# A change to a kernel

A Trainium2 kernel in raw Bass. Each change is traced through the code before it is run; then its result is given, and at the end why.

## The inputs

From the reference program:

~~~python
D_MODEL = 2048
BATCH = 1
SEQ = 256
DEPTH = 2
PLE_DIM = 256
N_EVEN = (DEPTH + 1) // 2
N_ODD = DEPTH // 2
CHUNK = 64
CONV_W = 4
EPS = 1e-6
A_DK = 128
A_WIDTH = D_MODEL // 2
A_HEADS = A_WIDTH // A_DK
A_DV = A_WIDTH // A_HEADS
A_QK = A_HEADS * A_DK
B_WIDTH = D_MODEL // 2
B_BLOCK = 128
B_BLOCKS = B_WIDTH // B_BLOCK
LRU_C = 8.0
C_DK = 128
C_DV = 256
C_WIDTH = D_MODEL
C_HEADS = C_WIDTH // C_DV
C_QK = C_HEADS * C_DK
EVEN_IN = 2 * A_QK + 2 * A_WIDTH + 2 * B_WIDTH
EVEN_MIX = A_WIDTH + B_WIDTH
ODD_IN = 2 * C_QK + 3 * C_WIDTH + 2 * C_HEADS
ODD_MIX = C_WIDTH
N_EVEN_2 = (DEPTH + 1) // 2
N_ODD_2 = DEPTH // 2
N_MEM = 256
ROPE_THETA = 500000.0
ROT_FRAC = 4
Q_BLOCK = 128
MLA_HEADS = 8
MLA_Q_RANK = 512
MLA_KV_RANK = 256
MLA_NOPE = 128
MLA_ROPE = 64
MLA_V = 128
MOBA_HEADS = 8
MOBA_DH = 128
MOBA_BLOCK = 256
MOBA_TOPK = 3
MOBA_QCHUNK = 32
SWA_HEADS = 16
SWA_KV_HEADS = 2
SWA_DH = 64
SWA_WINDOW = 128
DIL_HEADS = 6
DIL_DH = 128
MEM_HEADS = 4
MEM_DH = 128
def setup_inputs(seed=0):
    out = dict(first_inputs(seed))
    for name, value in second_inputs(seed + 1).items():
        if name != "x":
            out[name + "_2"] = value
    return out
def setup_inputs(seed=0):
    import zlib
    import numpy as np
    out = dict(_drawn_inputs(seed))
    spreads = {}
    factors = {'e_norm': 4.604,
     'a_lb_logits': 8.0,
     'a_norm': 7.356,
     'b_conv_b': 3.951,
     'b_b_r': 8.0,
     'b_b_i': 8.0,
     'o_norm': 5.548,
     'c_conv_b': 8.0,
     'c_b_i': 8.0,
     'c_norm': 8.0,
     'ple_norm': 4.487,
     'ev_norm_g_2': 8.0,
     'ev_q_norm_g_2': 8.0,
     'ev_kv_norm_g_2': 8.0,
     'ev_mem_norm_g_2': 8.0,
     'od_norm_g_2': 8.0,
     'od_sinks_2': 48.776,
     'od_mem_norm_g_2': 8.0,
     'final_norm_g_2': 7.852}
    for name, (base, spread) in spreads.items():
        noise = np.random.default_rng([zlib.crc32(name.encode()), seed]).standard_normal(out[name].shape)
        drawn = base * np.exp(spread * noise) if base else spread * noise
        out[name] = __import__('jax').numpy.asarray(drawn.astype(out[name].dtype))
    for name, factor in factors.items():
        out[name] = (out[name] * factor).astype(out[name].dtype)
    return out
~~~

## The kernel

This version passes the check below. Parts that the changes do not touch are left out, as marked.

~~~python
import numpy as np
T = 256
P = 128
D = 2048
KD = D // P
EPS = 1e-6
SLOTS = 4
CELLS_MAX = 4
NEG = -1.0e30
def stage_table():
    return [
        ("ein", "xa", 16, 12, 2),
        ("ein_zx", "xa", 16, 8, 2),
        ("ein_zb", "xa", 16, 4, 2),
        ("ple0", "xs", 2, 8, 2),
        ("eout", "xb", 16, 8, 2),
# ... lines 17 to 23 stand in the diff
        ("gate1", "xb", 16, 8, 2),
        ("evc", "xa", 16, 3, 2),
        ("evkpe", "xa", 16, 1, 1),
        ("evmem", "xb", 16, 4, 2),
        ("uq", "xs", 4, 6, 2),
        ("ukv", "xs", 2, 8, 2),
        ("evgate_a", "xa", 16, 4, 2),
        ("evmoba", "xa", 16, 14, 2),
        ("evgate_b", "xa", 16, 6, 2),
        ("evout", "xb", 20, 8, 2),
        ("odin", "xa", 16, 16, 2),
        ("odmem", "xb", 16, 4, 2),
        ("odgate", "xa", 16, 9, 2),
        ("odout", "xb", 18, 8, 2),
    ]
def unit_cells(blocks, nb):
    n = 2 if blocks < 16 else 8 if blocks == 16 else 10
    small, more = divmod(blocks, n)
    out, k = [], 0
    for q in range(n):
        m = small + (q < more)
        out.append([(kk, b) for kk in range(k, k + m) for b in range(nb)])
        k += m
# ... lines 47 to 54 stand in the diff
    out, unit0, pair0 = {}, 0, 0
    for row in stage_table():
        s = Stage(row, unit0, pair0)
        out[s.name] = s
        unit0 += s.pairs * s.upp
        pair0 += s.pairs
    return out
# ... lines 62 to 74 left out
def build(nc, A, out):
# ... lines 76 to 81 left out
    ADD, SUB, MUL, MAX = ALU.add, ALU.subtract, ALU.mult, ALU.max
    ds = bass.ds
    ST = stages()
    ctx = ExitStack()
    with ctx:
        def sb(name, shape, dt=F32):
            return ctx.enter_context(nc.sbuf_tensor(name, shape, dt))
        def sem(name):
            return ctx.enter_context(nc.semaphore(name))
        with nc.sbuf_tensor("oa", [P, 32, T], F32) as oa:
            pass
        xa = sb("xa", [P, 16, 2 * T], F32R)
        with nc.sbuf_tensor("ob", [P, 40, T], F32) as ob:
            pass
        xb = sb("xb", [P, 20, 2 * T], F32R)
        xs = sb("xs", [P, 6, 2 * T], F32R)
        h = sb("h", [P, KD, T])
        w = sb("w", [P, 44, T])
        raw = sb("raw", [P, SLOTS, CELLS_MAX * P])
        w_hi = sb("w_hi", [P, SLOTS, CELLS_MAX * P], F32R)
        w_lo = sb("w_lo", [P, SLOTS, CELLS_MAX * P], F32R)
        gs = sb("gs", [P, 2, 2, T])
        tb = sb("tb", [P, 2, T])
        sq = sb("sq", [P, 2, 2, T])
        sq_sum, sq_next = sq[:, 0, :, :], sq[:, 1, :, :]
# ... lines 107 to 112 stand in the diff
        cols = sb("cols", [P, NCOLS])
        ident = sb("ident", [P, P])
        ones = sb("ones", [P, P])
        gsel = sb("gsel", [P, 2, P])
        masks = sb("masks", [P, 4, 2, T])
        rope = sb("rope", [P, 2, 2, T])
        rot = sb("rot", [P, 2, P])
        lvl = sb("lvl", [P, 8, P], U8)
        ps = ctx.enter_context(nc.psum_tensor("ps", [P, 8, 512], F32))
        X = {"xa": xa, "xb": xb, "xs": xs}
        M_LSTM, M_CAUSAL, M_SWA, M_DIL = range(4)
        def col(name, n=None, at=0):
            c = COL_AT[name]
            return cols[:, c:c + dict(COLS)[name]] if n is None else cols[:, ds(c + at, n)]
        def wide(ap, n):
            return ap.unsqueeze(2).to_broadcast([P, n, T])
        def along(ap, n):
            return ap.unsqueeze(1).to_broadcast([P, n, T])
        x_loaded = [sem(f"x_loaded{i}") for i in range(4)]
        cols_loaded, consts_loaded = sem("cols_loaded"), sem("consts_loaded")
        unit_loaded = [sem(f"unit_loaded{i}") for i in range(SLOTS)]
        act_rounded, lo_ready, unit_used = sem("act_rounded"), sem("lo_ready"), sem("unit_used")
        pair_out = sem("pair_out")
# ... lines 136 to 141 stand in the diff
        out_stored = sem("out_stored")
        h_ready = sem("h_ready")
        par_in, par_exp, par_done = sem("par_in"), sem("par_exp"), sem("par_done")
        hg_sig, hg_q, hg_logf, hg_qk = sem("hg_sig"), sem("hg_q"), sem("hg_logf"), sem("hg_qk")
        hg_diff, hg_exp, hg_lv_in, hg_lv_out, hg_masked = (
            sem("hg_diff"), sem("hg_exp"), sem("hg_lv_in"), sem("hg_lv_out"), sem("hg_masked"))
        v_turned, v_copied = sem("v_turned"), sem("v_copied")
        hg_o, hg_ocopied = sem("hg_o"), sem("hg_ocopied")
        hn_sums, hn_var, hn_std, hn_gate = sem("hn_sums"), sem("hn_var"), sem("hn_std"), sem("hn_gate")
        lr_conv, lr_w, lr_pre, lr_act, lr_th, lr_fix, lr_root = (
            sem("lr_conv"), sem("lr_w"), sem("lr_pre"), sem("lr_act"), sem("lr_th"), sem("lr_fix"), sem("lr_root"))
        y_gate, y_done = sem("y_gate"), sem("y_done")
        g_sig = sem("g_sig")
        cv_pre, cv_sig, cv_done = sem("cv_pre"), sem("cv_sig"), sem("cv_done")
        mg_in, mg_exp, mg_lf, mg_g, mg_gcols, mg_max = (
            sem("mg_in"), sem("mg_exp"), sem("mg_lf"), sem("mg_g"), sem("mg_gcols"), sem("mg_max"))
        ml_s, ml_mask, ml_e, ml_p, ml_o, ml_den, ml_h, ml_sums, ml_var, ml_std = (
            sem("ml_s"), sem("ml_mask"), sem("ml_e"), sem("ml_p"), sem("ml_o"), sem("ml_den"), sem("ml_h"),
            sem("ml_sums"), sem("ml_var"), sem("ml_std"))
        ml_sq = sem("ml_sq")
        rp_sums, rp_taken, rope_loaded = sem("rp_sums"), sem("rp_taken"), sem("rope_loaded")
        at_s, at_neg, at_e, at_p, at_turned, at_pt, at_o, at_done = (
            sem("at_s"), sem("at_neg"), sem("at_e"), sem("at_p"), sem("at_turned"), sem("at_pt"), sem("at_o"),
            sem("at_done"))
        XR, n = {}, 0
        for name, pairs in (("x", 8), ("p0", 1), ("y0", 8), ("h0", 8), ("h1", 8), ("p1", 1), ("y1", 8),
# ... lines 168 to 170 left out
            n += pairs
        NORMS, n, m = {}, 0, 0
        for name, squares, additions in (("x", 8, 1), ("mem", 8, 7), ("ple0", 2, 1), ("h1", 8, 7), ("ple1", 2, 1),
# ... lines 174 to 177 left out
        STORED = {name: st.pair0 for name, st in ST.items()}
        ZX_AT, ZX_END, n = {}, {}, 2 * ST["ein_zx"].upp
        for slot in range(18):
            units = [2, 3, 3, 3, 3, 3, 3, 2, 2][slot % 9]
# ... lines 182 to 187 left out
        ROOTS = {"x": 0, "mem": 1, "ple0": 2, "h1": 3, "ple1": 4, "first": 5, "x2": 6, "cq": 7, "ckv": 8, "x3": 9,
                 "last": 10}
        STREAM = {"mem": 0, "p0": 8, "p1": 9, "mem2": 10, "mem3": 18}
        class Steps:
            def __init__(self, eng, s):
                self.eng, self.s, self.n = eng, s, 0
            def post(self, ins):
                self.n = self.n + 1
                ins.then_inc(self.s, 1)
            def wait(self):
                self.eng.wait_ge(self.s, self.n)
            def __call__(self, ins):
                self.post(ins)
                self.wait()
        def pairs_loop(eng, count, body, first=0, steps=None, per=0):
            trips = (count - first) // 2
            if trips >= 2:
                n0 = steps.n if steps else 0
                with eng.Fori(0, trips) as i:
                    for k in range(2):
                        if steps:
                            steps.n = n0 + i * (2 * per) + k * per
                        body(i * 2 + (first + k), (first + k) % 2)
                if steps:
                    steps.n = n0 + trips * 2 * per
                first += 2 * trips
            for p in range(first, count):
                body(p, p % 2)
        def banks(st, par, nb=None):
            at = 2 * ((st.pair0 + par) % 2)
            return slice(at, at + (nb or st.nb))
        def square_sums(name):
            if name == "x" or name[:3] == "ple":
                return w[:, 0:2, :], 0
            return {"x2": (w[:, 40:42, :], 1), "ckv": (sq_next, 1)}.get(name, (sq_sum, 0))
# ... lines 223 to 229 stand in the diff
            def load(st):
                wd = A["w_" + st.name]
                def pair(p, par):
                    at = 0
                    for q in range(st.upp):
                        slot, n, unit, _ = unit_of(st, p, par, q)
                        if not (isinstance(p, int) and unit < SLOTS):
                            sp.wait_ge(lo_ready, unit - SLOTS + 1)
                        src = wd[p] if isinstance(p, int) else wd[ds(p, 1)].rearrange("o p c -> (o p) c")
                        sp.dma_start(raw[:, slot, 0:n], src[:, at:at + n]).then_inc(unit_loaded[slot], 16)
                        at += n
                if st.unit0 == 0:
                    pair(0, 0)
                pairs_loop(sp, st.pairs, pair, first=int(st.unit0 == 0))
# ... lines 244 to 250 left out
        def _(pool):
            def split(st):
                def pair(p, par):
                    for q in range(st.upp):
                        slot, n, unit, _ = unit_of(st, p, par, q)
                        pool.wait_ge(act_rounded, unit + 1)
                        nc.gpsimd.tensor_tensor(w_lo[:, slot, 0:n], raw[:, slot, 0:n],
                                                w_hi[:, slot, 0:n].bitcast(F32), SUB).then_inc(lo_ready, 1)
                pairs_loop(pool, st.pairs, pair)
# ... lines 260 to 262 left out
        def _(pe):
            mm = nc.tensor.matmul
            def product(st, p, par, new=None, units=None):
                x, x0 = X[st.x], 4 if st.name == "ukv" else 0
                pair = st.pair0 + p
                units = range(st.upp) if units is None else units
                if units[0] == 0 and not (isinstance(p, int) and pair < 2):
                    pe.wait_ge(pair_out, pair - 1)
                bank = banks(st, par).start
                for q in units:
                    cells, slot = st.units[q], (par * st.upp + q) % SLOTS
# ... lines 274 to 279 stand in the diff
                        mm(to, w_hi[:, slot, at], x[:, x0 + k, 0:T], start=(k == 0), stop=False)
                        mm(to, w_hi[:, slot, at], x[:, x0 + k, T:2 * T], start=False, stop=False)
                        ins = mm(to, w_lo[:, slot, at], x[:, x0 + k, 0:T], start=False, stop=(k == st.blocks - 1))
                    ins.then_inc(unit_used, 1)
            def products(name, first=0, count=None, new=None, behind=None, peel=1):
                st = ST[name]
                count = st.pairs if count is None else count
                def pair(p, par):
                    product(st, p, par, new if isinstance(p, int) and p == 0 else None)
                    if behind:
                        behind(p, par)
                for p in range(first, first + peel):
                    pair(p, p % 2)
                pairs_loop(pe, count, pair, first + peel)
            def sums(name):
                acc, half = square_sums(name)
                _, _, squares, additions = NORMS[name]
                if ROOTS[name] and not half:
                    pe.wait_ge(var_ready, ROOTS[name])
                pe.wait_ge(sq_ready, squares)
                pe.wait_ge(sq_added, additions)
                for b in range(2):
                    ins = mm(ps[:, 7, half * T:half * T + T], ones[:, :], acc[:, b, :], start=(b == 0), stop=(b == 1))
                ins.then_inc(sums_ready, 1)
            turned = [0]
            def turn_values(name_blocks, buf, after_stored):
                pe.wait_ge(pair_out, after_stored)
                for k in range(0, len(name_blocks), 2):
                    n = turned[0]
                    if n >= 2:
                        pe.wait_ge(v_copied, n - 1)
                    for j, bl in enumerate(name_blocks[k:k + 2]):
                        for tt in range(2):
                            ins = nc.tensor.transpose(ps[:, 4 + n % 2, (2 * j + tt) * P:(2 * j + tt + 1) * P],
                                                      buf[:, bl, tt * P:(tt + 1) * P], ident[:, :])
                    ins.then_inc(v_turned, 1)
                    turned[0] += 1
# ... lines 317 to 327 left out
            pe.wait_ge(v_copied, 4)
            for g in range(2):
# ... lines 330 to 356 left out
                for hd in range(4):
# ... lines 358 to 360 left out
                    mm(o[:, P:T], v[:, 0:P], a[:, 1024 + hd * P:1024 + hd * P + P], start=True, stop=False)
                    ins = mm(o[:, P:T], v[:, P:T], a[:, hd * T + P:hd * T + T], start=False, stop=True)
                ins.then_inc(hg_o, 1)
            product(zb, 0, 0, units=range(4))
            for hd in range(8):
# ... lines 366 to 368 left out
                ins = mm(ps[:, 4 + hd // 2, (hd % 2) * T:(hd % 2 + 1) * T], ones[:, :], ob[:, 16 + hd, :],
                         start=True, stop=True)
            ins.then_inc(hn_sums, 1)
            product(zb, 0, 0, units=range(4, 8))
            pe.wait_ge(lr_w, 32)
            pe.wait_ge(hn_var, 1)
            for n in range(8):
# ... lines 376 to 378 left out
                for j in range(2):
                    wt = (sm, pt)[j][:, :, :, :].rearrange("p a b c -> p (a b c)")
                    ins = mm(ps[:, 4 + n % 2, j * T:(j + 1) * T], wt[:, n * P:(n + 1) * P], ob[:, 8 + n, :],
                             start=True, stop=True)
                ins.then_inc(lr_pre, 1)
                product(zb, 1, 1, units=range(n, n + 1))
            product(zb, 2, 0)
            product(zb, 3, 1)
            def tail(l):
                products(f"ple{l}", new=f"p{l}")
                products("eout" if l == 0 else "oout", 0, 2, new=f"y{l}", peel=2)
                sums(f"ple{l}")
                products("eout" if l == 0 else "oout", 2, peel=0)
                products(f"gate{l}", new=f"h{2 * l}")
            tail(0)
            products("oqk", 0, 1, new="h1")
# ... lines 395 to 420 stand in the diff
            def ml_scores(hd):
                if hd:
                    pe.wait_ge(ml_p, hd)
                    pe.wait_ge(ml_den, hd)
                for kt in range(2):
                    mm(ps[:, 4, kt * T + kt * P:(kt + 1) * T], w[:, 8 + hd, kt * P:(kt + 1) * P], w[:, hd, kt * P:T],
                       start=True, stop=True)
                one_m = ident[:, hd:hd + 1].to_broadcast([P, P])
                one_b = ident[:, ROW_F + hd:ROW_F + hd + 1].to_broadcast([P, P])
                mm(ps[:, 5, 0:T], one_m, gm, start=True, stop=True)
                mm(ps[:, 5, T:2 * T], one_m, gm, start=True, stop=False)
                mm(ps[:, 5, T:2 * T], one_b, gb, start=False, stop=True).then_inc(ml_s, 1)
            for hd in range(8):
# ... lines 434 to 438 left out
                for eb in range(2):
                    for kt in range(2):
                        mm(ps[:, 6, eb * T + kt * P:(eb + 1) * T], w[:, 16 + 2 * hd + eb, kt * P:(kt + 1) * P],
# ... lines 442 to 444 left out
                for kt in range(2):
                    ins = mm(ps[:, 7, kt * P:T], ones[:, :], pt[:, 0, kt, kt * P:T], start=(kt == 0), stop=(kt == 1))
# ... lines 447 to 449 left out
                for eb in range(2):
                    ins = mm(ps[:, 7, T:2 * T], ones[:, :], pt[:, 1, eb, :], start=(eb == 0), stop=(eb == 1))
# ... lines 452 to 464 left out
            def rotate(n, par, kind, at, nb, after):
                pe.wait_ge(pair_out, after)
# ... lines 467 to 472 left out
            def mla_behind(p, par):
                if p == 0:
                    pe.wait_ge(var_ready, ROOTS["ckv"] + 1)
# ... lines 476 to 481 left out
            def scores(heads, memory_ready):
                for i, hd in enumerate(heads):
                    if hd["mask"] is None:
                        pe.wait_ge(pair_out, memory_ready)
# ... lines 486 to 527 left out
            pe.wait_ge(v_copied, turned[0])
            pe.wait_ge(pair_out, STORED["ukv"] + 8)
# ... lines 530 to 537 left out
            pe.wait_ge(v_copied, turned[0])
# ... lines 539 to 543 left out
            pe.wait_ge(var_ready, ROOTS["x3"] + 1)
# ... lines 545 to 556 left out
            pe.wait_ge(v_copied, turned[0])
# ... lines 558 to 561 left out
        def _(act):
# ... lines 563 to 574 left out
            def rounded(st, p, q, par=None):
                slot, n, unit, loads = unit_of(st, p, p % 2 if par is None else par, q)
                act.wait_ge(unit_loaded[slot], loads)
                if not (isinstance(p, int) and unit < SLOTS):
                    act.wait_ge(unit_used, unit - SLOTS + 1)
                af(w_hi[:, slot, 0:n], raw[:, slot, 0:n], ACT.Copy).then_inc(act_rounded, 1)
            def stage(name, first=0, count=None, peel=1, behind=None, done=0):
                st = ST[name]
                count = st.pairs if count is None else count
                def pair(p, par):
                    for q in range(st.upp):
                        if not (isinstance(p, int) and p * st.upp + q < done):
                            rounded(st, p, q, par)
                        if behind:
                            behind(p, par, q)
                for p in range(first, first + peel):
                    pair(p, p % 2)
                pairs_loop(act, count, pair, first + peel)
            def square(name, j, src, gain=None):
                added = NORMS[name][1]
                static = isinstance(j, int)
                if name == "ckv":
                    dst = sq_next
                    act.wait_ge(sq_added, added)
                elif static and j == 0:
                    dst = square_sums(name)[0]
                    if name != "x2":
                        act.wait_ge(var_ready, ROOTS[name])
                else:
                    dst = w[:, 42:44, :] if name == "x2" else sq_next
# ... lines 605 to 609 left out
                if gain is None:
                    af(dst, src, ACT.Square).then_inc(sq_ready, 1)
# ... lines 612 to 617 left out
            def square_h(name, update, j):
                if update in HR:
                    act.wait_ge(h_ready, j + (HR[update] + 1))
                else:
                    act.wait_ge(pair_out, j + (ST[update].pair0 + 1))
# ... lines 623 to 626 left out
            def root(name, which):
                act.wait_ge(var_ready, ROOTS[name] + 1)
                af(rs[:, which, :], tb[:, 0, :], ACT.Sqrt).then_inc(std_ready, 1)
            copied = [0]
            def copy_values(blocks, buf):
                for k in range(0, len(blocks), 2):
                    n = copied[0]
                    act.wait_ge(v_turned, n + 1)
                    nb = len(blocks[k:k + 2])
                    if nb == 2 and blocks[k + 1] != blocks[k] + 1:
                        for j in range(2):
                            ins = af(buf[:, blocks[k + j], :], ps[:, 4 + n % 2, j * T:(j + 1) * T], ACT.Copy)
                            if j == 0:
                                step.post(ins)
                    else:
                        ins = af(buf[:, blocks[k]:blocks[k] + nb, :].rearrange("p a b -> p (a b)"),
                                 ps[:, 4 + n % 2, 0:nb * T], ACT.Copy)
                    ins.then_inc(v_copied, 1)
                    copied[0] += 1
# ... lines 646 to 677 left out
            act.wait_ge(pair_out, STORED["ein"] + 12)
# ... lines 679 to 722 left out
            act.wait_ge(pair_out, STORED["ein_zx"] + 8)
# ... lines 724 to 756 left out
            def zb_behind(p, par, q):
                if p == 1 and q == 1:
                    act.wait_ge(pair_out, STORED["ein_zb"] + 4)
                    af(ob[:, 32:40, :], w[:, 24:32, :], ACT.Sigmoid).then_inc(lr_root, 1)
            def tail(l, norm, ple_behind=None):
                ple, so, sg = ST[f"ple{l}"], ST["eout" if l == 0 else "oout"], ST[f"gate{l}"]
                def ple_norm(p, par, q):
                    static = isinstance(p, int)
                    if static and p == 0 and q in (4, 6):
                        act.wait_ge(pair_out, ple.pair0 + ple.pairs)
                        k = 8 * (q // 6)
                        af(w[:, k:k + 8, :], w[:, 16 + k:24 + k, :], ACT.Square).then_inc(sq_ready, 1)
                    if static and p == 2 and q == 4:
                        root(ple.name, RS_PLE)
                def gate_norm(p, par, q):
                    if not (isinstance(p, int) and p == 0):
# ... lines 773 to 776 left out
                stage(ple.name, peel=2, behind=lambda p, par, q: (
                    ple_behind(p, par, q) if ple_behind and isinstance(p, int) else None))
                stage(so.name, behind=ple_norm, peel=3)
                stage(sg.name, behind=gate_norm, peel=3)
            def gate_sigmoid(sg, p, par):
                act.wait_ge(unit_used, p * sg.upp + (sg.unit0 + sg.upp))
                act.wait_ge(pair_out, p + sg.pair0)
                if not (isinstance(p, int) and p < 2):
                    act.wait_ge(h_ready, p + (HR[sg.name] - 1))
                af(gs[:, par, :, :], ps[:, banks(sg, par), 0:T], ACT.Sigmoid).then_inc(pair_out, 1)
            tail(0, "h1", zb_behind)
# ... lines 788 to 792 left out
            def oqk_behind(p, par, q):
                if isinstance(p, int):
                    end_of_gate(p, q, ST["gate0"], "h1")
                    if p == 1 and q == 4:
                        root("h1", RS_LAYER)
            def conv_sigmoid(p, par):
                act.wait_ge(cv_pre, p * 2 + 2)
                if not (isinstance(p, int) and p < 2):
# ... lines 801 to 824 stand in the diff
                for q in range(4 * (c % 2) + start, 4 * (c % 2) + end):
                    rounded(ogz, p, q)
            def head_gates(hd):
                act.wait_ge(pair_out, STORED["ogz"] + 2 * hd + 2)
                if hd:
                    act.wait_ge(x_ready, XR["y1"] + hd)
                af(w[:, 36:40, :], oa[:, 4 * hd:4 * hd + 4, :], ACT.Sigmoid).then_inc(y_gate, 1)
# ... lines 832 to 875 left out
            def rank_norms(p, par, q):
                if p == 1 and q in (4, 6):
                    j = q // 6
                    act.wait_ge(pair_out, STORED["evc"] + j + 1)
                    square("cq", j, w[:, 29 + 2 * j:31 + 2 * j, :])
                if p == 2 and q == 4:
                    act.wait_ge(pair_out, STORED["evc"] + 3)
# ... lines 883 to 916 left out
            def attend(couples, gate, a, then):
# ... lines 918 to 925 left out
                for c, heads in enumerate(couples):
                    p, _, last = gate_chunk(couples, c)
# ... lines 928 to 933 left out
                    if last == st.upp:
                        act.wait_ge(pair_out, st.pair0 + p + 1)
                        af(gs[:, (st.pair0 + p) % 2, :, :], tb[:, :, :], ACT.Sigmoid).then_inc(g_sig, 1)
# ... lines 937 to 946 left out
            def out_norm(st, norm):
                def behind(p, par, q):
# ... lines 949 to 975 left out
        def _(dve):
            step = Steps(dve, dve_step)
            tt, ts, stt, cp = (nc.vector.tensor_tensor, nc.vector.tensor_scalar, nc.vector.scalar_tensor_tensor,
                               nc.vector.tensor_copy)
            def split(src, gain, x, kt, count):
                if gain is not None:
                    step(tt(tb[:, :, :], src, wide(gain, 2), MUL))
                    src = tb[:, :, :]
                hi = x[:, ds(kt, 2), 0:T]
                step(cp(hi, src))
                tt(x[:, ds(kt, 2), T:2 * T], src, hi.bitcast(F32), SUB).then_inc(x_ready, 1)
                dve.wait_ge(x_ready, count)
            def sums_of(st, p, par):
                dve.wait_ge(unit_used, p * st.upp + (st.unit0 + st.upp))
                return ps[:, banks(st, par), 0:T]
            def take(st, p, par, dst, scale):
                tt(dst, sums_of(st, p, par), along(rs[:, scale, :], st.nb), MUL).then_inc(pair_out, 1)
            def store(name, buf, at, scale, first=0, count=None, adding=None, behind=0):
                st = ST[name]
                def pair(p, par):
                    dst = buf[:, ds(p * st.nb + at, st.nb), :]
                    take(st, p, par, dst, scale)
                    if adding:
                        add_squares(adding, p - behind)
                pairs_loop(dve, st.pairs if count is None else count, pair, first)
                dve.wait_ge(pair_out, STORED[name] + (st.pairs if count is None else count))
            def take_plain(st, p, par):
                cp(w[:, ds(p * 2 + 16, 2), :], sums_of(st, p, par)).then_inc(pair_out, 1)
                dve.wait_ge(pair_out, st.pair0 + p + 1)
            def take_ple(l, p):
                take_plain(ST[f"ple{l}"], p, p % 2)
            def root(name, which, width):
                half = square_sums(name)[1]
# ... lines 1009 to 1015 stand in the diff
                acc = square_sums(name)[0]
                dve.wait_ge(sq_ready, j * n + (at + second + 1))
                tt(acc, acc, w[:, 42:44, :] if second else sq_next, ADD).then_inc(sq_added, 1)
                dve.wait_ge(sq_added, j * n + (added + second + 1 - n))
            def fold_squares(name):
                dve.wait_ge(sq_ready, NORMS[name][2])
                step(tt(w[:, 0:8, :], w[:, 0:8, :], w[:, 8:16, :], ADD))
# ... lines 1023 to 1036 stand in the diff
                dve.wait_ge(stream_loaded[n % 2], loads)
                split(sm[:, n % 2, :, :], gain, x, kt, j + (XR[name] + 1))
            def log1p(y, z, zz, p):
                step(ts(z, y, 2.0, None, ADD))
                step(nc.vector.reciprocal(z, z))
                step(tt(z, z, y, MUL))
                step(tt(zz, z, z, MUL))
                step(ts(p, zz, 1.0 / 21, None, MUL))
# ... lines 1045 to 1047 left out
                step(ts(p, p, 2.0, None, MUL))
# ... lines 1049 to 1055 left out
            step(tt(small[:, 24:32], l0, l1, MAX))
            step(tt(small[:, 0:8], l0, small[:, 24:32], SUB))
            step(tt(small[:, 8:16], l1, small[:, 24:32], SUB))
            step(stt(small[:, 40:48], lam, -1.0, lam, MUL, MAX))
            ts(small[:, 16:24], small[:, 40:48], -1.0, None, MUL).then_inc(par_in, 1)
            root("x", RS_LAYER, D)
            store("ein", w, 0, RS_LAYER, 0, 3)
# ... lines 1063 to 1066 left out
            step(ts(small[:, 32:40], small[:, 24:32], -1.0, 1.0, MUL, ADD))
            log1p(small[:, 16:24], small[:, 0:8], small[:, 8:16], small[:, 40:48])
            step(ts(small[:, 0:8], lam, -1.0, 0.0, MUL, MAX))
            step(tt(small[:, 40:48], small[:, 40:48], small[:, 0:8], ADD))
            step(ts(small[:, 40:48], small[:, 40:48], 8.0, None, MUL))
            ts(small[:, 48:56], small[:, 40:48], -1.0, None, MUL).then_inc(par_done, 1)
# ... lines 1073 to 1103 left out
            for g in range(2):
                qg, kg = w[:, 4 * g:4 * g + 4, :], ob[:, 8 + 4 * g:12 + 4 * g, :]
                b = w[:, 8 + 4 * g:12 + 4 * g, :].rearrange("p a b -> p (a b)")
                def differences(level):
                    e = (ob[:, 16:20, :] if level % 2 else ob[:, 34:38, :]).rearrange("p a b -> p (a b)")
                    size = 2 ** level
                    half = size // 2
# ... lines 1111 to 1144 left out
                def masked(level):
# ... lines 1146 to 1153 left out
                    else:
                        cp(am[:, 1024:1536], ps[:, 4, :]).then_inc(hg_masked, 1)
# ... lines 1156 to 1226 left out
            def tail(l, x_out, x_h, x_next, gain_next, x_next_buf):
# ... lines 1228 to 1230 left out
                def out_pair(p, par):
                    hp = h[:, ds(p * 2, 2), :]
                    tt(hp, hp, sums_of(so, p, par), ADD).then_inc(pair_out, 1)
                    dve.wait_ge(pair_out, so.pair0 + p + 1)
# ... lines 1235 to 1241 left out
                def gate_pair(p, par):
# ... lines 1243 to 1247 left out
                    dve.wait_ge(pair_out, sg.pair0 + p + 1)
                    step(tt(tb[:, :, :], gs[:, par, :, :], pl, MUL))
                    tt(hp, hp, tb[:, :, :], ADD).then_inc(h_ready, 1)
                    dve.wait_ge(h_ready, p + (HR[f"gate{l}"] + 1))
                    split(hp, col(gain_next, 2, p * 2), x_next_buf, p * 2, p + (XR[x_next] + 1))
                def add_h(j):
                    for name in (("h1",) if l == 0 else ("first", "x2")):
# ... lines 1255 to 1257 left out
                pairs_loop(dve, 8, gate_pair, 2, steps=step, per=5)
                add_h(7)
            tail(0, "eout", "h0", "h1", "o_norm", xb)
            root("h1", RS_LAYER, D)
            store("oqk", w, 0, RS_LAYER)
            store("ogate", w, 32, RS_LAYER)
            gx, gb, gm, t0, t1, t2, t3 = (w[:, 32 + i, :] for i in range(7))
            step(ts(gx, gx, col("c_gate_b"), None, ADD))
            step(ts(t0, gx, 0.0, None, ALU.min))
            stt(t1, gx, -1.0, gx, MUL, MAX).then_inc(mg_in, 1)
            dve.wait_ge(mg_exp, 1)
            log1p(t1, t2, t3, gm)
            step(tt(t0, t0, gm, SUB))
            step(ts(t2, t1, 0.0, 1.0, MUL, ADD))
            nc.vector.tensor_tensor_scan(gb, t2, t0, 0.0, MUL, ADD).then_inc(mg_lf, 1)
            dve.wait_ge(mg_lf, 1)
            def convolve(p, par):
                for b in range(2):
                    src, acc = w[:, ds(p * 2 + b, 1), :], w[:, 38 + 2 * par + b:39 + 2 * par + b, :]
                    def tap(k):
                        return col("c_conv_w", 1, p * 2 + (16 * k + b))
                    step(ts(acc, src, tap(3), col("c_conv_b", 1, p * 2 + b), MUL, ADD))
                    for k in (2, 1):
                        sh = 3 - k
                        step(stt(acc[:, :, sh:T], src[:, :, 0:T - sh], tap(k), acc[:, :, sh:T], MUL, ADD))
                    stt(acc[:, :, 3:T], src[:, :, 0:T - 3], tap(0), acc[:, :, 3:T], MUL, ADD).then_inc(cv_pre, 1)
                dve.wait_ge(cv_pre, p * 2 + 2)
            def silu(p, par):
                dve.wait_ge(cv_sig, p + 1)
# ... lines 1287 to 1304 stand in the diff
                if c % 2 == 0:
                    store("ogz", oa, 0, RS_LAYER, 3 + c // 2, 4 + c // 2)
            def finish(hd):
                hb, og, z = w[:, 16 + 2 * hd:18 + 2 * hd, :], oa[:, 4 * hd:4 * hd + 2, :], oa[:, 4 * hd + 2:4 * hd + 4, :]
                step.post(tt(hb, hb, wide(col("c_norm", 2, 2 * hd), 2), MUL))
                dve.wait_ge(y_gate, hd + 1)
                step(tt(z, z, w[:, 38:40, :], MUL))
# ... lines 1312 to 1314 left out
            for hd in range(8):
                dve.wait_ge(ml_s, hd + 1)
                step.post(tt(sm[:, 0, 0, :], masks[:, M_LSTM, 0, :], ps[:, 5, 0:T], ADD))
# ... lines 1318 to 1322 left out
                step.post(stt(pt[:, 0, 0, :], ps[:, 4, 0:T], float(P) ** -0.5, sm[:, 0, 0, :], MUL, MUL))
# ... lines 1324 to 1328 left out
                tt(w[:, 43, :], w[:, 40, :], w[:, 41, :], MAX).then_inc(ml_den, 1)
# ... lines 1330 to 1334 left out
                ts(w[:, 42, :], ps[:, 7, T:2 * T], 1.0 / (2 * P), EPS, MUL, ADD).then_inc(ml_var, 1)
# ... lines 1336 to 1356 left out
            ts(v, v, EPS, None, ADD).then_inc(var_ready, 1)
            dve.wait_ge(std_ready, ROOTS["x2"] + 1)
# ... lines 1359 to 1377 left out
            def rotate(n, par, kind, at, nb):
# ... lines 1379 to 1383 left out
                tt(x, x, tb[:, 0:nb, :], ADD).then_inc(rp_taken, 1)
# ... lines 1385 to 1389 left out
            def softmax_in(heads, a):
                for i, hd in enumerate(heads):
# ... lines 1392 to 1412 left out
                    else:
                        step(ins)
                        ts(s4[:, 0:2], s4[:, 6:8], col("sinks", 1, hd["sink"]), -1.0, MAX, MUL).then_inc(at_neg, 1)
# ... lines 1416 to 1431 left out
            def keep(heads, a):
                for i, hd in enumerate(heads):
                    vb, v0, vn, p0 = hd["v"]
                    dve.wait_ge(at_o, a + i + 1)
                    cp(w[p0:p0 + vn, hd["o"], :], ps[p0:p0 + vn, 6 + i, 0:T]).then_inc(at_done, 1)
            gates = [0]
            def gate_in(st, p):
                pair = st.pair0 + p
                take(st, p, p % 2, tb[:, :, :], RS_LAYER)
                dve.wait_ge(pair_out, pair + 1)
# ... lines 1442 to 1448 left out
            def attend(couples, gate, a, x_at, x_count):
# ... lines 1450 to 1452 left out
                for c, heads in enumerate(couples):
                    p, _, last = gate_chunk(couples, c)
# ... lines 1455 to 1465 left out
            def results_pair(name, rope_at, kind, nb, memory_behind=False):
                st = ST[name]
                def pair(p, par):
                    dst = w[:, ds(p * 2, 2), :]
# ... lines 1470 to 1472 left out
                    if nb:
                        dve.wait_ge(pair_out, p + STORED[name])
# ... lines 1475 to 1480 left out
            def add_out(name, x_next, gain):
# ... lines 1482 to 1489 left out
                def pair(p, par):
# ... lines 1491 to 1493 left out
                    tt(hp, hp, sums_of(st, p, par), ADD).then_inc(pair_out, 1)
                    dve.wait_ge(pair_out, st.pair0 + p + 1)
# ... lines 1496 to 1521 left out
            for k in range(4):
                hk = h[:, 4 * k:4 * k + 4, :]
                tt(hk, hk, along(rs[:, RS_LAYER, :], 4), MUL).then_inc(h_ready, 1)
# ... lines 1525 to 1560 left out
def constants():
    f = np.float32
    ident = np.eye(P, dtype=f)
# ... lines 1564 to 1581 left out
    lvl = np.zeros((P, 4, 2, P), f).reshape(P, 8, P)
# ... lines 1583 to 1586 left out
    def rope(width, dim):
# ... lines 1588 to 1591 left out
        for at in range(0, P, width):
# ... lines 1593 to 1602 left out
    out = dict(ident=ident, gsel=gsel, masks=masks, lvl=lvl.reshape(P, 4, T))
    for name, a, b in (("ev", 0, 1), ("od", 2, 3)):
        out["rope_" + name] = np.stack([kinds[a][0], kinds[b][0]], 1)
        out["rot_" + name] = np.stack([kinds[a][1], kinds[b][1]], 1)
    return out
def channel_cols(v):
    v = np.asarray(v)
    return np.ascontiguousarray(v.reshape(-1, P).T)
def token_blocks(x):
    x = np.asarray(x)
# ... lines 1613 to 1618 stand in the diff
    ST = stages()
    i = {k: np.asarray(v) for k, v in i.items()}
    out = dict(constants())
    out["x"] = token_blocks(i["x"][0])
    out["p"] = np.stack([token_blocks(i["p"][l, 0]) for l in range(2)])
    out["mem"] = np.ascontiguousarray(token_blocks(i["mem_2"][0]).reshape(P, 8, 2, T).transpose(1, 0, 2, 3))
    for name in ("w_r", "w_i"):
        out[name] = np.ascontiguousarray(i["b_" + name][0].transpose(1, 0, 2)).reshape(P, 8 * P)
# ... lines 1627 to 1640 left out
    out["cols"] = np.ascontiguousarray(np.concatenate([c[n] for n, _ in COLS], 1))
# ... lines 1642 to 1648 left out
    W["oqk"], W["ov"] = o[:, 0:2048], o[:, 2048:4096]
    W["ogz"] = o[:, 4096:8192].reshape(D, 2, 8, 256).transpose(0, 2, 1, 3).reshape(D, 4096)
# ... lines 1651 to 1671 left out
    for name, st in ST.items():
# ... lines 1673 to 1687 left out
~~~

## The check

Each version is built for the chip and then run in the instruction-level simulator with its race detector on. The run must end, and the outputs must be finite and agree with the reference within bounds. A version can fail by a data race, a semaphore race, a deadlock, NaN or inf, wrong values, a read of memory that it has not written, or a refusal by the build. The simulator fills memory that was never written with NaN and refuses most reads of bytes that still belong to an earlier tile. The race detector takes semaphore waits and drains, with what follows from them, as order. Queue order serves between TensorE's matmuls and transposes, except in the row-tile case below; on another engine it does not order a compute instruction's write after an earlier compute instruction's read, whatever the distance. It also counts as data races, when nothing orders them, two engines on one PSUM bank and 32-partition quadrant, reads included; two matmuls from different row tiles of one tiling mode into one bank and quadrant; and two Pool instructions in which different Q7 cores both read or both write the same 16 partitions, the cores being counted from each operand's start partition. A wait on an engine's compute instruction covers its earlier compute instructions. Most reads of SBUF or PSUM bytes last written under another tensor's name are refused, padding included.

## Change 1, to the kernel above

~~~diff
--- before.py
+++ after.py
@@ -17,7 +17,7 @@
         ("gate0", "xa", 16, 8, 2),
         ("oqk", "xb", 16, 8, 2),
         ("ogate", "xb", 16, 1, 1),
-        ("ov", "xb", 16, 8, 2),
+        ("ov", "xb", 16, 4, 2, 512),
         ("ogz", "xb", 16, 16, 2),
         ("ple1", "xs", 2, 8, 2),
         ("oout", "xa", 16, 8, 2),
@@ -47,8 +47,10 @@
     return out
 class Stage:
     def __init__(self, row, unit0, pair0):
-        self.name, self.x, self.blocks, self.pairs, self.nb = row
-        self.units = unit_cells(self.blocks, self.nb)
+        self.name, self.x, self.blocks, self.pairs, self.nb = row[:5]
+        self.width = row[5] if len(row) > 5 else 0
+        self.units = [[(k, 0)] for k in range(self.blocks)] if self.width else unit_cells(self.blocks, self.nb)
+        self.sizes = [self.width or len(u) * P for u in self.units]
         self.upp = len(self.units)
         self.unit0, self.pair0 = unit0, pair0
 def stages():
@@ -107,6 +109,7 @@
         rs = sb("rs", [P, 4, T])
         RS_LAYER, RS_PLE, RS_Q, RS_MEM = range(4)
         RS_KV = RS_PLE
+        rst = sb("rst", [P, 2])
         sm = sb("sm", [P, 2, 2, T])
         pt = sb("pt", [P, 2, 2, T])
         small = sb("small", [P, 64])
@@ -136,6 +139,7 @@
         x_ready = sem("x_ready")
         sq_ready, sq_added, sums_ready = sem("sq_ready"), sem("sq_added"), sem("sums_ready")
         var_ready, std_ready = sem("var_ready"), sem("std_ready")
+        rs_ready, turned_ready, rst_ready = sem("rs_ready"), sem("turned_ready"), sem("rst_ready")
         dve_step, act_step = sem("dve_step"), sem("act_step")
         ones_set = sem("ones_set")
         stream_loaded = [sem("stream_loaded0"), sem("stream_loaded1")]
@@ -223,7 +227,7 @@
         def unit_of(st, p, par, q):
             turn, slot = divmod(par * st.upp + q, SLOTS)
             loads = (p - par) * (st.upp * 16 // SLOTS) + (st.unit0 // SLOTS + turn + 1) * 16
-            return slot, len(st.units[q]) * P, st.unit0 + p * st.upp + q, loads
+            return slot, st.sizes[q], st.unit0 + p * st.upp + q, loads
         block = ctx.enter_context(nc.Block())
         @block.sync
         def _(sp):
@@ -274,6 +278,16 @@
                     if new:
                         pe.wait_ge(x_ready, XR[new] + cells[-1][0] // 2 + 1)
                     pe.wait_ge(lo_ready, st.unit0 + p * st.upp + q + 1)
+                    if st.width:
+                        (k, _), = cells
+                        for t in range(2):
+                            to = ps[:, bank + t, 0:st.width]
+                            high, low = (x[:, x0 + k, half * T + t * P:half * T + (t + 1) * P] for half in range(2))
+                            mm(to, high, w_hi[:, slot, 0:st.width], start=(k == 0), stop=False)
+                            mm(to, high, w_lo[:, slot, 0:st.width], start=False, stop=False)
+                            ins = mm(to, low, w_hi[:, slot, 0:st.width], start=False, stop=(k == st.blocks - 1))
+                        ins.then_inc(unit_used, 1)
+                        continue
                     for c, (k, b) in enumerate(cells):
                         at = slice(c * P, c * P + P)
                         to = ps[:, bank + b, 0:T]
@@ -395,26 +409,29 @@
             sums("h1")
             products("oqk", 1)
             products("ogate")
-            products("ov", 0, 2, peel=2)
+            pe.wait_ge(rs_ready, 1)
+            for t in range(2):
+                ins = mm(ps[:, 7, T + t:T + t + 1], rs[:, RS_LAYER, t * P:(t + 1) * P], ident[:, 0:1],
+                         start=True, stop=True)
+            ins.then_inc(turned_ready, 1)
+            products("ov", 0, 1)
             pe.wait_ge(mg_lf, 1)
             gx, gb, gm = w[:, 32, :], w[:, 33, :], w[:, 34, :]
             mm(ps[:, 6, 0:T], gsel[:, 0, :], gx, start=True, stop=False)
             mm(ps[:, 6, 0:T], gsel[:, 1, :], gb, start=False, stop=True).then_inc(mg_g, 1)
-            pe.wait_ge(var_ready, ROOTS["h1"] + 1)
+            pe.wait_ge(rst_ready, 1)
             for st_ in range(2):
                 c = slice(8 * st_, 8 * st_ + 8)
                 mm(ps[:, 7, c], gx[:, st_ * P:(st_ + 1) * P], gsel[:, 0, 0:8], start=True, stop=False)
                 ins = mm(ps[:, 7, c], gb[:, st_ * P:(st_ + 1) * P], gsel[:, 1, 0:8], start=False, stop=True)
             ins.then_inc(mg_g, 1)
-            products("ov", 2, peel=0)
+            products("ov", 1, peel=3)
             ogz = ST["ogz"]
             for p in range(4):
                 product(ogz, p, p % 2)
-                if p in (1, 2):
-                    turn_values(range(8 * p + 8, 8 * p + 16), w, STORED["ov"] + 8)
             def gates_chunk(c):
                 product(ogz, 4 + c // 2, (c // 2) % 2, units=range(4 * (c % 2), 4 * (c % 2) + 4))
-            pe.wait_ge(v_copied, 12)
+            pe.wait_ge(pair_out, STORED["ov"] + 4)
             pe.wait_ge(cv_done, 8)
             pe.wait_ge(mg_max, 1)
             pe.wait_ge(mg_gcols, 1)
@@ -801,24 +818,18 @@
                     act.wait_ge(cv_done, p - 1)
                 af(sm[:, par, :, :], w[:, 38 + 2 * par:40 + 2 * par, :], ACT.Sigmoid).then_inc(cv_sig, 1)
             def conv_behind(p, par, q):
-                static = isinstance(p, int)
-                if q == 1 and not (static and p < 2):
-                    conv_sigmoid(p - 2, par)
-                if static and p == 0 and q == 7:
+                if p == 0 and q == 4:
                     act.wait_ge(mg_in, 1)
                     af(w[:, 36, :], w[:, 36, :], ACT.Exp, scale=-1.0).then_inc(mg_exp, 1)
-                if static and p == 3 and q == 5:
+                if q in (7, 14):
+                    conv_sigmoid(2 * p + q // 14, q // 14)
+                if p == 1 and q == 13:
                     act.wait_ge(mg_g, 2)
                     af(small[:, 0:16], ps[:, 7, 0:16], ACT.Copy).then_inc(mg_gcols, 1)
-            def values_behind(p, par, q):
-                if p < 2 and q == 1:
-                    conv_sigmoid(6 + p, p)
-                if p in (2, 3) and q == 3:
-                    copy_values(range(8 * p, 8 * p + 8), w)
             stage("oqk", peel=2, behind=oqk_behind)
             stage("ogate")
             stage("ov", behind=conv_behind, peel=4)
-            stage("ogz", count=4, peel=4, behind=values_behind)
+            stage("ogz", count=4, peel=4)
             ogz = ST["ogz"]
             def gates_chunk(c, start=0, end=4):
                 p = 4 + c // 2
@@ -1009,7 +1020,7 @@
                 dve.wait_ge(sums_ready, ROOTS[name] + (2 if name in ("first", "cq") else 1))
                 ts(tb[:, 0, :], ps[:, 7, half * T:half * T + T], 1.0 / width, EPS, MUL, ADD).then_inc(var_ready, 1)
                 dve.wait_ge(std_ready, ROOTS[name] + 1)
-                inverse(rs[:, which, :], tb[:, 0, :], tb[:, 1, :])
+                inverse(rs[:, which, :], tb[:, 0, :], tb[:, 1, :], name == "h1")
             def add_squares(name, j):
                 at, added, _, _ = NORMS[name]
                 n, second = (2, int(name == "x2")) if name in ("first", "x2") else (1, 0)
@@ -1023,14 +1034,18 @@
                 step(tt(w[:, 0:4, :], w[:, 0:4, :], w[:, 4:8, :], ADD))
                 tt(w[:, 0:2, :], w[:, 0:2, :], w[:, 2:4, :], ADD).then_inc(sq_added, 1)
                 dve.wait_ge(sq_added, NORMS[name][3])
-            def inverse(r, v, t):
+            def inverse(r, v, t, told=False):
                 step(nc.vector.reciprocal(r, r))
-                newton(r, v, t)
-            def newton(r, v, t):
+                newton(r, v, t, told)
+            def newton(r, v, t, told=False):
                 step(tt(t, r, r, MUL))
                 step(tt(t, t, v, MUL))
                 step(ts(t, t, -0.5, 1.5, MUL, ADD))
-                step(tt(r, r, t, MUL))
+                if told:
+                    tt(r, r, t, MUL).then_inc(rs_ready, 1)
+                    dve.wait_ge(rs_ready, 1)
+                else:
+                    step(tt(r, r, t, MUL))
             def streamed(name, j, par, gain, x, kt):
                 n = STREAM[name] + par
                 loads = 16 * (n // 2 + 1) if isinstance(j, int) and j == par else (j - par) * 8 + 16 * (n // 2 + 1)
@@ -1287,18 +1302,30 @@
                 tt(w[:, ds(p * 2, 2), :], w[:, 38 + 2 * par:40 + 2 * par, :], sm[:, par, :, :], MUL).then_inc(cv_done, 1)
                 dve.wait_ge(cv_done, p + 1)
             sv = ST["ov"]
-            def values_pair(p, par):
-                dst = w[:, ds(p * 2 + 16, 2), :]
-                take(sv, p, par, dst, RS_LAYER)
-                if not (isinstance(p, int) and p == 0):
-                    silu(p - 1, 1 - par)
-                convolve(p, par)
-            values_pair(0, 0)
-            values_pair(1, 1)
-            dve.wait_ge(mg_g, 1)
-            nc.vector.tensor_tensor_scan(gm, t2, ps[:, 6, 0:T], 0.0, MUL, MAX).then_inc(mg_max, 1)
+            def values(p):
+                par = (sv.pair0 + p) % 2
+                dve.wait_ge(unit_used, sv.unit0 + (p + 1) * sv.upp)
+                for t in range(2):
+                    ins = ts(w[:, 16 + 4 * p:20 + 4 * p, t * P:(t + 1) * P],
+                             ps[:, 2 * par + t, :].rearrange("p (a b) -> p a b", b=P), rst[:, t:t + 1], None, MUL)
+                    if t == 0:
+                        step.post(ins)
+                ins.then_inc(pair_out, 1)
+            for p in range(4):
+                convolve(2 * p, 0)
+                if p:
+                    silu(2 * p - 1, 1)
+                convolve(2 * p + 1, 1)
+                silu(2 * p, 0)
+                if p == 0:
+                    dve.wait_ge(turned_ready, 1)
+                    cp(rst[:, :], ps[:, 7, T:T + 2]).then_inc(rst_ready, 1)
+                    dve.wait_ge(rst_ready, 1)
+                values(p)
+                if p == 0:
+                    dve.wait_ge(mg_g, 1)
+                    nc.vector.tensor_tensor_scan(gm, t2, ps[:, 6, 0:T], 0.0, MUL, MAX).then_inc(mg_max, 1)
             dve.wait_ge(mg_max, 1)
-            pairs_loop(dve, 8, values_pair, 2, steps=step, per=6)
             silu(7, 1)
             store("ogz", oa, 0, RS_LAYER, 0, 3)
             def gates_chunk(c):
@@ -1613,6 +1640,8 @@
     return np.ascontiguousarray(x.T.reshape(-1, P, T).transpose(1, 0, 2))
 def weight_pairs(wt, st):
     wt = np.asarray(wt)
+    if st.width:
+        return np.ascontiguousarray(wt.reshape(st.blocks, P, st.pairs, st.width).transpose(2, 1, 0, 3)).reshape(st.pairs, P, -1)
     cells = wt.reshape(st.blocks, P, st.pairs, st.nb, P)
     return np.ascontiguousarray(cells.transpose(2, 1, 0, 3, 4)).reshape(st.pairs, P, -1)
 def layout(i):
~~~

### Trace

1. The hunks in order.
- Table row `("ov", "xb", 16, 4, 2, 512)`: 4 pairs, nb 2, width 512.
- `Stage`: `width`, `units` (16 one-block units), `sizes`.
- New SBUF `rst` [P,2]; new semaphores `rs_ready`, `turned_ready`, `rst_ready`.
- `unit_of`: length from `st.sizes[q]`.
- PE `product`: width branch, x as stationary operand, weights as moving operand.
- PE mid-section: two transposing matmuls into bank 7 columns 256 and 257; `ov` order; `rst_ready` replaces the `var_ready` wait; `turn_values` removed; the `v_copied` 12 wait becomes a `pair_out` wait.
- ACT: `conv_behind` re-timed; `values_behind` and its copies removed.
- DVE: `root`/`inverse`/`newton` signal `rs_ready`; `values` replaces `values_pair`.
- Host: `weight_pairs` for width.

2. Unit numbering. Old `ov`: blocks 16 gives 8 units per pair, 8 pairs, 64 units. New: 16 units times 4 pairs, 64 units. Later `unit0` values are unchanged. Pair count falls by 4, an even number, so later `(pair0+par)%2` bank parities stay. `STORED` follows `pair0`. Slots: `divmod(par*16+q, 4)`; loads for p=3, par=1, q=15: (3-1)*(16*16//4)=128, plus (unit0//4 + 7 + 1)*16. Units before it in the stage: 48+15=63, and 63//4=15, so 16 loads are due, 256 = 128+128. It agrees. Unit bytes: 512 columns equal `CELLS_MAX*P`, so the slot fits.

3. Weight layout. `wt.reshape(16,128,4,512).transpose(2,1,0,3)` gives [pair, channel, block, 512]; `load` takes `at` += 512 per unit, so unit q is block q. The DRAM total, 4*128*8192, equals the old 8*128*4096. Where the DRAM shape is declared is left out; the old shape (8,128,4096) may be taken from the array or from `ST`, and no printed line fixes it.

4. Product operands. `high = x[:, k, t*128:(t+1)*128]` is [K=128 channels, M=128 tokens], F32R; moving `w_hi` [128,512]; output `ps[:, bank+t, 0:512]` is exactly one 2 KiB bank. Result is tokens on partitions, value columns free. Does `(x, x0+k, half*T+t*P ...)` match the split halves? The high half sits in 0:T and the low in T:2T, as the old lines read. The generator expression inside `build` closes over `t`, `k`, `x0`, `P` and is unpacked at once, so late binding does no harm. Start flags: bank t is opened only at k=0 and covers its own bank; two groups lie in different banks. `unit_used` on the last matmul covers the unit.

5. `new` waits and the loop. `products("ov", 0, 1)` has peel 1: pair 0. `pairs_loop(pe, 1, pair, 1)` gives trips 0 and an empty range. `products("ov", 1, peel=3)` runs pairs 1..3 with count 4, then nothing more. Total 4. `peel` loop par: p%2. PE wait: `pair_out >= pair-1` before pair p reuses banks, which means pairs up to pair-2 are taken. Old semantics are kept.

6. PE parity. `banks(st, par).start` is `2*((pair0+par)%2)`; DVE `par=(sv.pair0+p)%2` and reads `ps[:, 2*par+t, :]`. Equal.

7. Transposing matmul: `mm(ps[:,7,256+t:257+t], rs[:,0,t*128:...], ident[:,0:1])` computes sum over partitions of rs[k,m]*ident[k,0] = rs[0, m], on partition m. `rs` is F32 and identical on partitions since the sums come through `ones`. The operands are both fp32, as other fp32 matmuls here. Who else holds bank 7? The "h1" sums went to `ps[:,7,0:T]`, half 0, read by `ts(tb...)` in DVE `root`. PE waits `rs_ready>=1`, posted after that read on DVE through stepped instructions, so the read is complete. `rs_ready` is incremented only for `name == "h1"`, once in the printed calls.

8. Is there a cycle at `rs_ready`? PE issues `oqk` and `ogate` first. `root("h1")` on DVE needs `sums_ready` from `sums("h1")`, earlier on PE, and `std_ready` from ACT within `oqk_behind` p==1, q==4. PE needs `pair_out` for `oqk` pair 2, which follows `root`. `ogate` comes after. No cycle.

9. DVE order. After `root`, stores `oqk`, `ogate`, then the gate chain waits `mg_exp`. ACT posts `mg_exp` in `ov` behind p==0, q==4 after rounding units 0..4. Unit 4 of `ov` needs `unit_used` of the unit before by four, namely unit 0 of `ov`, so PE must finish `ov` unit 0. PE `ov` pair 0 waits `pair_out >= pair-1`, which is the pair two back, the last `oqk` pair, stored before. `turned` matmul needs only `rs_ready`. Closed. ACT `mg_in` wait: DVE posts `mg_in` after the `ogate` store, needing PE `ogate` only.

10. ACT trip p=0: q=7 calls `conv_sigmoid(0,0)`, waiting `cv_pre>=2`; DVE posts it in `convolve(0,0)` after `mg_lf`, which needs only `mg_exp`. q=14: `conv_sigmoid(1,1)` waits `cv_pre>=4`; DVE order is convolve 0, convolve 1, silu 0, with no dependence on ACT beyond sig 1. Then DVE waits `turned_ready` (done on PE), and `values(0)` waits `unit_used` for all 16 units; ACT must round unit 15, after q=14. Unit 15 is rounded after `conv_sigmoid(1)`, satisfied by `convolve(1)`, before `values(0)`. No cycle.

11. PE after pair 0: `mg_lf` done; bank 6 matmuls post `mg_g` 1; then `rst_ready>=1`, posted by DVE before `values(0)`. DVE next waits `unit_used` for pair 0 (complete), then `mg_g>=1`. No cycle. `mg_g` 2 is posted after `rst_ready`. ACT at p==1, q==13 waits `mg_g>=2`: PE posts before pair 1. Closed. Bank 7 columns 0:16 are written after `rst_ready`, so DVE's read of bank 7 is done; ACT reads after `mg_g` 2, and nothing else uses bank 7 then until `mg_gcols`.

12. Trip p=1: DVE does convolve(2,0), silu(1,1), convolve(3,1), silu(2,0). silu(1) waits `cv_sig>=2`, posted at ACT p=0 q=14. ACT p=1 q=7 `conv_sigmoid(2,0)` waits `cv_pre>=6` and, p not < 2, `cv_done >= 1` (p-1=1): silu(0). Good. q=14 calls `conv_sigmoid(3,1)`: `cv_pre>=8`, `cv_done>=2`, silu(1), before convolve(3). Rounding of `ov` pair-1 units up to 14 by ACT needs PE to use pair-1 units, whose banks wait `pair_out` of the `ogate` pair, done. Pair 2 waits `pair_out` of `ov` pair 0, `values(0)`. Last trip: convolve(6), silu(5), convolve(7), silu(6), values(3), then silu(7) outside the loop.

13. Buffers of convolution. Does `convolve(2,0)` overwrite `w[:,38:40]` while ACT's sigmoid 0 or silu 0 reads it? silu(0) waited `cv_sig>=1` and `cv_done>=1` before. convolve(2p+1,1) at p=1 writes 40:42; silu(1) precedes it. At p=0 slot 36 (`t1`... t1=w[36], t2=w[37]... gx..t3 is 32..38) : list index gives gx 32, gb 33, gm 34, t0 35, t1 36, t2 37, t3 38. `t3` shares 38 with the accumulator, finished by stepped `log1p`. `t2` at 37 is needed by the mg_max scan and convolutions touch 38..41 only. Good.

14. Value storage. `w[:, 16+4p:20+4p, t*128:...]`: p=3 reaches 31. Column 512p+128a+c lies at w[16+4p+a, t*128+c] with tokens on partitions. Old `turn_values`: block bl (128 value channels), position j, tt; transposed `ps[:, (2j+tt)*128...]` copied to buf[:, bl, tt*128+...]: tokens on partitions, block bl, tt. Same layout, and `mm(... w[:, 16+2hd+eb, kt*P...])` consumes it. Scale: `rst[:, t]` per token. Correct. Are the old contents of w 16:32 free? In the tail they hold the ple0 results read by `gate_pair` and by ACT squares earlier; the old `values_pair` wrote the same slots at the same phase.

15. Ordering of the two `ts`: the t=0 write is `step.post`; the t=1 write increments `pair_out`. Consumers wait `pair_out >= STORED["ov"]+4`; a wait on a compute instruction covers the earlier compute instructions of its engine. PE waits that and `cv_done` 8. Does `finish`'s in-place `hb` write after PE reads have its own wait? It is unchanged. The `step.post` count is carried by `steps.n`, static here.

16. `turned[0]`/`copied[0]` counts: both fell by 8 couples' worth: old p in (1,2), 8 blocks each gives 4 each, 8 in all, on both sides. Old wait `v_copied>=12` implies 4 earlier, plus 8. Later printed waits use `turned[0]`, which is dynamic. But are the earlier 4 counted in `turned[0]`? The same function supplies them. Parity of `n%2` stays as 8 is even.

17. Removed order: `copy_values` of ACT wrote w and read banks 4 and 5; PE `ml_scores` writes bank 4 and 5 first. Earlier readers of banks 4/5, the lr stages among them, are long passed via `pair_out`, `mg_max` waits on DVE, and ACT through `mg_gcols`. `var_ready` wait removed on PE: `rs_ready` implies it. Removed `dve.wait_ge(pair_out)` for self store: `finish` reads w after PE and `ml_*` chains. `sq`/`tb` untouched.

18. PSUM neighbours: DVE reads bank 7 only after `turned_ready`; PE meanwhile writes banks 2, 3 and 6. DVE's bank 6 scan waits `mg_g` 1. `rst` read in `ts` after its own `rst_ready` wait. `rst` adds 8 bytes per partition. The pointer scalar and PSUM input are legal for DVE; output is SBUF. Semaphores grow by three; the total is not counted here.

19. Forecast: the riskiest access is the `rst` column route through bank 7, closed by `pe.wait_ge(rs_ready, 1)` and `pe.wait_ge(rst_ready, 1)`. Every traced wait is met and no fault was found; a pass is expected, with the unprinted declaration of DRAM shapes as the residue.

Verdict before the run: it passes the check (chance of passing: 80 in 100).

### Result

The version passed the check. It also gave the right result on a Trainium2 chip.

## Why change 1 passed

A near version failed with a data race:

~~~text
PsumBankConflict: PSUM bank conflict (core 0): PE WRITE(ps) and the earlier DVE READ(ps) both use PSUM bank 7, partitions 0-31, and nothing orders them: the earlier instruction is DVE instruction #461 and engine PE is only synchronized with DVE instructions through #459.
Prior Instruction I-25833 : DVE TensorCopy wait:S[turned_ready]>=1 out=[dt.float32@rst_set:[[2, 128], [1, 2]]] in=[dt.float32@ps_set+3840:[[4096, 128], [1, 2]]]  update:S[dve_step]++1
[cut]
~~~

From that version to this one:

~~~diff
--- before.py
+++ after.py
@@ -140,5 +140,5 @@
         sq_ready, sq_added, sums_ready = sem("sq_ready"), sem("sq_added"), sem("sums_ready")
         var_ready, std_ready = sem("var_ready"), sem("std_ready")
-        rs_ready, turned_ready = sem("rs_ready"), sem("turned_ready")
+        rs_ready, turned_ready, rst_ready = sem("rs_ready"), sem("turned_ready"), sem("rst_ready")
         dve_step, act_step = sem("dve_step"), sem("act_step")
         ones_set = sem("ones_set")
@@ -420,5 +420,5 @@
             mm(ps[:, 6, 0:T], gsel[:, 0, :], gx, start=True, stop=False)
             mm(ps[:, 6, 0:T], gsel[:, 1, :], gb, start=False, stop=True).then_inc(mg_g, 1)
-            pe.wait_ge(var_ready, ROOTS["h1"] + 1)
+            pe.wait_ge(rst_ready, 1)
             for st_ in range(2):
                 c = slice(8 * st_, 8 * st_ + 8)
@@ -1320,5 +1320,6 @@
                 if p == 0:
                     dve.wait_ge(turned_ready, 1)
-                    step(cp(rst[:, :], ps[:, 7, T:T + 2]))
+                    cp(rst[:, :], ps[:, 7, T:T + 2]).then_inc(rst_ready, 1)
+                    dve.wait_ge(rst_ready, 1)
                 values(p)
                 if p == 0:
~~~

The easiest break is bank 7. PE writes columns `T` and `T+1` for the turned scale, DVE copies them with `cp(rst[:, :], ps[:, 7, T:T + 2])`, and PE then writes columns 0 to 15 of the same bank. The columns are disjoint, but the check's stated rule counts two engines on one bank and quadrant. The Trainium skill's PSUM page says such a pair collides on the chip even at different addresses.

`pe.wait_ge(rst_ready, 1)` keeps it right: its only increment hangs on that copy. Earlier, `pe.wait_ge(rs_ready, 1)` orders the turning matmuls after the read of the "h1" sums in that bank.

The near version waited for `var_ready` at `ROOTS["h1"] + 1`, which is 4. That is posted inside `root`, before the scale is inverted, so it says nothing of the later copy; `rs_ready` already implies it. The copy incremented only `dve_step`, as the message shows for its TensorCopy (DVE #461), while PE was ordered only through #459. The message does not print the PE write; likely it is the first `mm(ps[:, 7, c], ...)`. The near version on a chip: not run; by the skill page its overlap could raise the collision error. The new version ran right there.

The trace in hindsight. The forecast was right. Step 11 decided it: it orders the columns 0:16 write after `rst_ready`, with DVE's read done. Step 7 closes the earlier read by `rs_ready`.

Step 17 is false in "Removed dve.wait_ge(pair_out) for self store": the removed lines hold no such wait; the old `values_pair` called `take`, which posts `pair_out` and does not wait for it. Its claim about earlier readers of banks 4 and 5 leans on left-out lines. The layout and load counts in steps 2, 3 and 14 recount correctly.

The run settles two open doubts: the DRAM shape in step 3 and the semaphore total in step 18 were both accepted.

To carry over. To carry over: when a change puts a new small result into a PSUM bank and quadrant that another matmul group uses soon after, check that PE's next write there is ordered after the read of that result, by a wait on the read itself, on a later compute instruction or drain of the same engine, or on what follows from them, even at disjoint columns, and not only by a wait on an earlier post from the same engine.
